# A change to a kernel

A Trainium2 kernel in raw Bass. Each change is traced through the code before it is run; then its result is given, and at the end why.

## The inputs

From the reference program:

~~~python
D_MODEL = 1024
BATCH = 1
SEQ = 256
DEPTH = 1
DEC_BATCH = 1
DEC_SEQ = 512
PAST_LEN = 128
HEAD_DIM = 64
N_Q_HEADS = 8
N_KV_HEADS = 2
GQA_GROUP = N_Q_HEADS // N_KV_HEADS
ATTN_WIDTH = N_Q_HEADS * HEAD_DIM
KV_WIDTH = N_KV_HEADS * HEAD_DIM
WINDOW = 128
BLOCK = 128
ROPE_DIM = HEAD_DIM // 4
ROPE_THETA = 500000.0
HYENA_WIDTH = D_MODEL // 2
HYENA_ORDER = 2
SHORT_CONV = 3
FILTER_EMB = 33
FILTER_HIDDEN = 64
N_DIRS = 2
FILTER_OUT = N_DIRS * HYENA_ORDER * HYENA_WIDTH
DECAY_PCT_SHORT = 0.3
DECAY_PCT_LONG = 1.5
DECAY_TARGET = 1e-2
DECAY_SHIFT = 0.05
D_FF = 4 * D_MODEL
NORM_EPS = 1e-6
Q_END = ATTN_WIDTH
K_END = Q_END + KV_WIDTH
V_END = K_END + KV_WIDTH
HY_END = V_END + (HYENA_ORDER + 1) * HYENA_WIDTH
IN_PROJ_WIDTH = HY_END + 2 * D_MODEL
NEG_INF = -1e30
kernel_name = 'hybrid_swa_hyena_adaln_encoder'
~~~

The reference program's inputs, by name, type and shape:

~~~text
x_prompt: float32 [1, 256, 1024]
x_sample: float32 [1, 512, 1024]
c_prompt: float32 [1, 1024]
c_sample: float32 [1, 1024]
w_ada: float32 [1, 1024, 6144]
b_ada: float32 [1, 6144]
norm1_g: float32 [1, 1024]
w_in: float32 [1, 1024, 4352]
attn_sink: float32 [1, 8]
conv_w: float32 [1, 3, 1536]
conv_b: float32 [1, 1536]
filt_w1: float32 [1, 33, 64]
filt_b1: float32 [1, 64]
filt_freq1: float32 [1, 64]
filt_w2: float32 [1, 64, 64]
filt_b2: float32 [1, 64]
filt_freq2: float32 [1, 64]
filt_w3: float32 [1, 64, 2048]
hyena_bias: float32 [1, 2, 512]
w_attn_o: float32 [1, 512, 1024]
w_hyena_o: float32 [1, 512, 1024]
w_out: float32 [1, 1024, 1024]
norm2_g: float32 [1, 1024]
w_up: float32 [1, 1024, 4096]
w_down: float32 [1, 4096, 1024]
w_ada_final: float32 [1024, 2048]
b_ada_final: float32 [2048]
final_g: float32 [1024]
~~~

## The kernel

This version passes the check below. Parts that the changes do not touch are left out, as marked.

~~~python
from contextlib import ExitStack
import concourse.bass as bass
from concourse import mybir
F32 = mybir.dt.float32
F32R = mybir.dt.float32r
ALU = mybir.AluOpType
ACT = mybir.ActivationFunctionType
P = 128
D = 1024
KD = D // P
TS, TP = 512, 256
T = TS + TP
NTB = T // P
# ... lines 14 to 17 left out
NJ = 4
# ... lines 19 to 42 left out
UNITS = ((0, 0, 2), (0, 2, 2), (1, 0, 4))
STEPS = [(u, r) for r in range(2) for u in range(3)]
LONG = [n for n, (u, _) in enumerate(STEPS) if UNITS[u][0] == 0]
ATT = [(qb, jh) for qb in range(NTB) for jh in range(2)]
ATT_ROWS = (0, 2, 1, 3)
MODS = 4
# ... lines 49 to 67 left out
def att_keys(qb):
    lo, hi = (0, 4) if qb < 4 else (4, 6)
    first, last = max(qb - 1, lo), min(qb + 1, hi - 1)
    return first, last - first + 1, P * (first - qb + 1)
def program(nc, a, out_T):
    with ExitStack() as ctx:
        def sem(name):
            return ctx.enter_context(nc.semaphore(name))
        def region(*layouts):
            def size(layout):
                total = 0
                for _, shape, _ in layout:
                    n = 1
                    for d in shape[1:]:
                        n *= d
                    total += n
                return total
            assert max(map(size, layouts)) == size(layouts[-1])
            got = []
            for layout in layouts[:-1]:
                with ExitStack() as e:
                    got.append([e.enter_context(nc.sbuf_tensor(*t)) for t in layout])
            got.append([ctx.enter_context(nc.sbuf_tensor(*t)) for t in layouts[-1]])
            return got
        def sb(name, shape, dt=F32):
            return ctx.enter_context(nc.sbuf_tensor(name, shape, dt))
# ... lines 94 to 102 stand in the diff
         (_, cb3, junk3, _, ring3, s3f, c_st),
         (cos, sin, rt, vtmp, S0, PT0, S1, PT1, _, mask, _),
         (_, rawF, rawFp),
         (gst, tabF_lo, tabF_hi, tabFp_hi, spec, cm, Z, tabI, tabIp, tabFp_lo, pc, _), (hid,)) = region(
            [("n0_h", [P, 2, T], F32), ("filt_arg", [P, T], F32), ("filt_h1", [64, T], F32), ("filt_h2_hilo", [P, T], F32R),
             ("filt_zh", [P, T], F32), ("filt_red", [P, T], F32), ("filt_turn", [P, T], F32),
             ("filt_tab", [P, 4, 2, 256], F32), ("filt_decay", [P, 4, 512], F32), ("filt_decay_p", [P, 2, 512], F32),
             ("filt_tab_p", [P, 4, P], F32)],
            [("r2_gap3", [P, 5 * T], F32), ("filt_w3_lo", [P, 2, D], F32R)],
            [("r2_gap4", [P, PK * T], F32), ("c_rows3", [P, 2, D], F32), ("dot_out3", [P, D], F32), ("r2_gap5", [P, PK * T], F32),
             ("dot_ring3", [P, D], F32), ("s3_sum", [P, PK * P], F32), ("c_st", [P, 2, 2, HALF], F32)],
            [("rope_cos", [P, T], F32), ("rope_sin", [P, T], F32), ("rope_rot", [P, T], F32),
# ... lines 115 to 123 left out
        (mraw_b,), (cb, ring, junk), (eo, eoT_hi, Y, yeo, yfull), (xT,) = region(
# ... lines 125 to 129 left out
        ((xT0, mraw), (_, w2s), (taps, fout, fE_a, fE_b, w3h), (w3s, _, w3), (xv, qk, V), (_, eoT_lo), (_, gin),
         (_, ring2, junk2, cb2), (wT, _, wX), (t4_hi, s1f, _, t1, t4_lo, t2, t3, s2f), (t_f2, _, t_f1, _, t_f3), (tmp, sqB, accB, tnB, hfB, yT, _)) = region(
# ... lines 132 to 150 left out
        NB = [(None, accA, None, hfA), (sqB, accB, tnB, hfB), (sqB, accB, tnB, hfB)]
# ... lines 152 to 163 left out
        S, PT = (S0, S1), (PT0, PT1)
        sc1 = sb("scale1_sum", [P, KD, 2])
        z_in, fw12 = fin[0:33, 0:T], fin[:, T:T + 64 + P]
# ... lines 167 to 170 left out
        es = sb("att_sinke", [P, 2, NJ])
        den = sb("att_den", [P, 2, NJ])
        rden = sb("att_rden", [P, 2, NJ])
        epsc = sb("eps", [P, 1])
        rs = sb("norm_rstd", [P, NTB])
        acc_ps = ctx.enter_context(nc.psum_tensor("acc_ps", [P, 2, 1024], F32))
        wk = ctx.enter_context(nc.psum_tensor("wk", [P, 2048], F32))
        c_d = nc.dram_tensor("c_spill", [16, P], F32).ap()
# ... lines 179 to 184 left out
        ld_vec, ld_filt, ld_w3, ld_filt2, ld_rope, ld_x2 = (
            sem(n) for n in ("ld_vec", "ld_filt", "ld_w3", "ld_filt2", "ld_rope", "ld_xback"))
        ld_x = [sem(f"ld_x{k}") for k in range(KD)]
        ld_mod = [sem(f"ld_mod_half{i}") for i in range(4 * MODS)]
        m_rows, m_turned = sem("mod_rows_done"), sem("mod_turned")
        ld_dot = [sem(f"ld_dot{i}") for i in range(3)]
        c_turned, c_row, c_saved, ld_c = (sem(n) for n in ("c_turned", "c_row", "c_saved", "ld_c"))
# ... lines 192 to 197 left out
        fm_ready, f_arg, f_sin = sem("fm_ready"), sem("f_arg"), sem("f_sin")
# ... lines 199 to 202 left out
        m_sum, m_out, sqrt_set = sem("mod_sum"), sem("mod_out"), sem("sqrt_set")
        n_sq, n_acc, n_ps, n_std, n_rstd, n_spread, n_t, n_hf, n_hi, n_lo = (
            sem(n) for n in ("n_sq", "n_acc", "n_ps", "n_std", "n_rstd", "n_spread", "n_t", "n_hf", "n_hi", "n_lo"))
# ... lines 206 to 252 left out
        p_first = [sum(att_keys(q)[1] for q, _ in ATT[:n]) for n in range(len(ATT))]
# ... lines 254 to 284 left out
        def mod_bank(g):
            return wk[:, 1024 + 512 * (g % 2):1536 + 512 * (g % 2)]
        def mod_piece(p):
            if p == 4 * MODS - 1:
                return mraw_c[:]
# ... lines 290 to 310 left out
        def w_last(m):
            return (whi[m], wlo[m]) if m < 2 else (wA[:, m - 2, 0], wA[:, m - 2, 1])
        def blocks(h):
            return range(4 * h, 4 + 2 * h)
        def last_sum(b):
            c = 1024 + 512 * (b - blocks(1)[0])
            return wk[:, c:c + 1]
# ... lines 318 to 341 left out
        def st_ps(q, j):
            c = 512 * ((7 * q + j) % 4)
            return wk[:, c:c + HALF]
# ... lines 345 to 355 left out
        def mod_load(q, p):
            if sum(MRING) <= p < 4 * MODS - 1:
                q.wait_ge(m_used, 2 * (p - sum(MRING)) + 2)
            g, i = divmod(p, 4)
            q.dma_start(mod_piece(p), w_adaP[g, :, 2 * i:2 * i + 2]).then_inc(ld_mod[p], 16)
        def x_load(q, k):
            q.dma_start(xT0[:, k], a["x_T"][:, k]).then_inc(ld_x[k], 16)
        @block.sync
        def _(sp):
            def weights(t):
                s = t % 2
                if t >= 2:
                    sp.wait_ge(hi_done, t - 1)
                    sp.wait_ge(lo_done, t - 1)
                sp.dma_start(raw[s][:], w_pre[t]).then_inc(landed[s], 16)
# ... lines 371 to 383 stand in the diff
            sp.dma_start(mask[:], a["t_mask"]).then_inc(ld_rope, 16)
            sp.wait_ge(n_hi, KD)
            sp.wait_ge(n_lo, KD)
            for dst, name in ((cos, "t_cos"), (sin, "t_sin")):
                sp.dma_start(dst[:], a[name]).then_inc(ld_rope, 16)
            def rope_swap(j):
                sp.wait_ge(acc_free[(T_Q + j) % 2], (T_Q + j) // 2 + 1)
                sp.wait_ge(rope_step, 1)
                if j:
                    sp.wait_ge(rope_done, j)
                for h in range(0, P, HD):
# ... lines 395 to 429 left out
            def up_weights(c, first=0):
                with sp.Fori(first, KD // 2) as i:
# ... lines 432 to 488 left out
                if m in Y_DVE:
                    nd += 1
                    sp.wait_ge(y_dve, nd)
                else:
                    na += 1
                    sp.wait_ge(y_act, KD + na)
                sp.dma_start(y_out(1, m), yT[:, m, half(1)]).then_inc(stored, 16)
            sp.wait_ge(stored, 16 * 2 * KD)
        @block.gpsimd
        def _(pool):
            pool.memset(ones[:], 1.0).then_inc(ones_set, 1)
# ... lines 500 to 506 stand in the diff
            pool.dma_start(w3[:], a["filt_w3"]).then_inc(ld_w3, 16)
            pool.dma_start(dec[:], a["t_decay_s"]).then_inc(ld_filt2, 16)
            pool.dma_start(ftab[:], a["t_filt_s"]).then_inc(ld_filt2, 16)
            pool.dma_start(dec_p[:], a["t_decay_p"]).then_inc(ld_filt2, 16)
            pool.dma_start(ftab_p[:], a["t_filt_p"]).then_inc(ld_filt2, 16)
            pool.wait_ge(m_used, KD * MODS)
            pool.wait_ge(c_saved, 16)
            pool.dma_start(cb[:].rearrange("p g n -> p (g n)"), c_d.rearrange("r n -> (r n)").partition_broadcast(P)).then_inc(ld_c, 16)
            pool.dma_start(pairs[0:1, :], a["hyena_bias"]).then_inc(ld_filt2, 16)
            def dot_load(n):
                if n >= 3:
# ... lines 518 to 523 left out
            for f, (g, r, kind, pq, kt) in enumerate(FU):
# ... lines 525 to 528 left out
                if kind == 1 and (g, kt) != (0, 0):
                    for k in range(2 - g):
                        if g == 0 and k == 0:
                            pool.wait_ge(spec_first, MODS + e // 2 + 1)
# ... lines 533 to 602 left out
            pool.wait_ge(c_saved, 16)
            pool.dma_start(cb2[:].rearrange("p g n -> p (g n)"), c_d.rearrange("r n -> (r n)").partition_broadcast(P)).then_inc(ld_c, 16)
            def late_loads(first, last):
                with pool.Fori(first // 2, last // 2) as i:
# ... lines 607 to 612 left out
            pool.dma_start(cb3[:].rearrange("p g n -> p (g n)"), c_d.rearrange("r n -> (r n)").partition_broadcast(P)).then_inc(ld_c, 16)
# ... lines 614 to 617 left out
        def _(pe):
            def gemm_k(slot, hi, lo, k, src, first, last):
                for i, (w, x) in enumerate(((hi, 0), (hi, 1), (lo, 0))):
                    for h in range(2):
                        mm = pe.matmul(acc_ps[:, slot, 512 * h:512 * h + HALF], w[:, k, :], src[:, x, k, HALF * h:HALF * h + HALF],
                                       start=(first and i == 0), stop=(last and i == 2))
# ... lines 624 to 644 left out
            def mod_row(g, k):
                p = 4 * g + k // 2
                if k % 2 == 0:
                    pe.wait_ge(ld_mod[p], 16)
                if (g, k) == (0, 0):
                    pe.wait_ge(cpad_done, 2)
                if (g, k) == (1, 0):
                    pe.wait_ge(c_row, 1)
                if k == 0 and g >= 2:
                    pe.wait_ge(m_out, 2 * (g - 1))
                pe.matmul(mod_bank(g)[32 * (k % 4):32 * (k % 4) + 32], cpad[:, k, :], mod_piece(p)[:, k % 2, :],
                          start=(k < 4), stop=(k >= KD - 4)).then_inc(m_used, 1)
            def mod_turn(g):
                pe.wait_ge(m_rows, g + 1)
                for j in range(4):
                    c = 512 * (g % 3) + P * j
                    mm = pe.matmul(mod_bank(g)[:, 2 * j:2 * j + 2], mrow[:, c:c + P], vT[:, V_SEL:V_SEL + 2], start=True, stop=True)
                mm.then_inc(m_turned, 1)
            def warm(n, to=wk[:, 1024:1280]):
                for _ in range(n):
                    pe.matmul(to, ident, ones[:].rearrange("p (o n) -> p o n", o=1).broadcast_to([P, 2, P]),
                              start=True, stop=True)
            def turn_c():
                pe.wait_ge(cact_done, 1)
                pe.matmul(wk[0:16, 1536:1536 + P], cact[:], ident, start=True, stop=True).then_inc(c_turned, 1)
            def norm_sum(q, h=0):
                pe.wait_ge(n_acc, KD if q == 0 else KD + 16 * (q - 1) + KD * h + KD)
                c = 0 if q == 0 else 1024
                for b in range(NTB) if q == 0 else blocks(h):
                    mm = pe.matmul(wk[:, c + b:c + b + 1], NB[q][1][:, P * b:P * b + P], ones[:, 0:1], start=True, stop=True)
                mm.then_inc(n_ps, 1)
            def norm_spread(q, h=0):
                pe.wait_ge(n_rstd, 1 if q == 0 else 2 * q + h)
                for b in range(NTB) if q == 0 else blocks(h):
                    c = P * b
                    mm = pe.matmul(wk[:, c:c + P], rs[:, b:b + 1].broadcast_to([P, P]), ident,
# ... lines 681 to 693 left out
            def filt_mlp(layer):
                for c0, L in GROUPS:
                    if layer == 0:
                        mm = pe.matmul(acc_ps[0:64, 0, c0:c0 + L], fw12[0:33, 0:64], z_in[:, c0:c0 + L], start=True, stop=True)
                    else:
                        mm = pe.matmul(acc_ps[:, 1, c0:c0 + L], fw12[:, 64:64 + P], h1[:, c0:c0 + L], start=True, stop=True)
                mm.then_inc(fm_ready, 1)
            def filt_unit(f):
# ... lines 702 to 711 left out
                if kind == 0:
                    for j in range(2):
# ... lines 714 to 719 left out
                        for i, w in enumerate((w3h, w3l)):
                            mm = pe.matmul(wk[:, c + 512 * j:c + 512 * j + 512], zst[:, times],
                                           w[:, p, 512 * r:512 * r + 512], start=(i == 0), stop=(i == 1))
                else:
# ... lines 724 to 726 left out
                    if g == 0 and q == 0:
                        for j in range(2):
                            mm = pe.matmul(wk[:, c + 512 * j:c + 512 * j + 512], tab[:, 2 * p, j, 0:P], taps[:, p, j, :],
                                           start=True, stop=True)
                    elif g == 0:
                        for kt in range(2):
                            for j in range(2):
                                mm = pe.matmul(wk[:, c + 512 * kt:c + 512 * kt + 512],
                                               tab[:, 2 * p + 1, j, P * kt:P * kt + P], taps[:, p, 2 + j, :],
                                               start=(j == 0), stop=(j == 1))
                    for odd in range(2 if g else 0):
                        for j in range(n_e):
                            mm = pe.matmul(wk[:, c + 512 * odd:c + 512 * odd + 512],
                                           tab[:, 2 * p + odd, j, P * q:P * q + P], taps[:, p, (2 * r if g else 0) + odd * n_e + j, :],
                                           start=(j == 0), stop=(j == n_e - 1))
                mm.then_inc(f_ready, 1)
            def first(s, k):
                if k == 0:
                    pe.wait_ge(hi_done, s + 1)
                    pe.wait_ge(lo_done, s + 1)
                    pe.wait_ge(f_step, (1, 7)[s])
                pe.wait_ge(n_hi, k + 1)
                pe.wait_ge(n_lo, k + 1)
# ... lines 750 to 785 stand in the diff
            mod_turn(3)
            for k in range(4, KD - 1):
                first(1, k - 2)
                first(0, k)
            first(1, KD - 3)
            first(0, KD - 1)
            first(1, KD - 2)
            first(1, KD - 1)
            def turn_v():
                pe.wait_ge(acc_free[T_V % 2], T_V // 2 + 1)
                pe.wait_ge(f_free, len(FU) - 1)
                for b in range(NTB):
                    mm = pe.transpose(wk[:, P * b:P * b + P], vtmp[:, P * b:P * b + P], ident)
# ... lines 799 to 804 left out
            def scores(n):
                qb, jh = ATT[n]
                first, nk, _ = att_keys(qb)
                for i, r in enumerate(ATT_ROWS):
# ... lines 809 to 811 left out
                    pe.matmul(wk[:, c:c + P * nk], qk[h, j, P * qb:P * qb + P], qk[h, 4, P * first:P * (first + nk)],
                              start=True, stop=True).then_inc(s_ready, 1)
            def turned(n):
                nk = att_keys(ATT[n][0])[1]
                pe.wait_ge(s_norm, n + 1)
                for kb in range(nk):
                    c = take("turned", n, kb)
                    for j in range(NJ):
                        mm = pe.transpose(wk[:, c + P * j:c + P * j + P], S[n % 2][:, j, P * kb:P * kb + P], ident)
                    mm.then_inc(p_ready, 1)
            def values(n):
                first, nk, _ = att_keys(ATT[n][0])
                done = p_first[n]
                c = take("values", n, 0)
                for kb in range(nk):
                    pe.wait_ge(p_copied, done + kb + 1)
                    for kv in range(2):
                        mm = pe.matmul(wk[HD * kv:HD * kv + HD, c:c + 256], V[:, first + kb, HD * kv:HD * kv + HD],
                                       PT[n % 2][:, kb, 256 * kv:256 * kv + 256], start=(kb == 0), stop=(kb == nk - 1))
                mm.then_inc(o_ready, 1)
            def turn(n):
                g, _, nct = UNITS[STEPS[n][0]]
                pe.wait_ge(fold_done, n + 1)
                for e in range(2):
# ... lines 836 to 842 left out
                    for i, row in enumerate(rows):
                        mm = pe.transpose(wk[:, c + P * i:c + P * i + P], row, ident)
                    mm.then_inc(turn_ready, 1)
            def forward(n):
                g, _, nct = UNITS[STEPS[n][0]]
# ... lines 848 to 850 left out
                if g == 0:
                    for b in range(4):
# ... lines 853 to 855 left out
                        for i, (tab, v) in enumerate(terms):
                            mm = pe.matmul(wk[:, c:c + 512], tab[:, b, :], v[:, cols], start=(i == 0), stop=(i == 2))
                        mm.then_inc(fwd_ready, 1)
                    return
                for b in range(4):
                    c = take("forward", n, b)
                    ks, x = b // 2, b % 2
                    for d in range(2):
# ... lines 864 to 867 left out
                        for i, (w, y) in enumerate(((0, 0), (0, 1), (1, 0))):
                            mm = pe.matmul(wk[:, c + 256 * d:c + 256 * d + 256], tabs[w], v[y], start=(i == 0), stop=(i == 2))
                    mm.then_inc(fwd_ready, 1)
            def inverse(n):
                g, _, nct = UNITS[STEPS[n][0]]
# ... lines 873 to 875 left out
                for ct in range(nct):
# ... lines 877 to 886 left out
                    for o, terms in parts:
                        for i, (w, x) in enumerate(terms):
                            mm = pe.matmul(wk[:, c + o:c + o + P], w, x, start=(i == 0), stop=(i == 1))
# ... lines 890 to 943 left out
            def up(c, first=0):
                with pe.Fori(first, KD // 2) as i:
# ... lines 946 to 1031 left out
            up(0, first=1)
# ... lines 1033 to 1072 left out
        def _(act_e):
            act_e.dma_start(fin[:], a["filt_in"]).then_inc(ld_filt, 16)
            act_e.dma_start(sink[:], a["attn_sink"].partition_broadcast(P)).then_inc(ld_rope, 16)
            def split_w(t, s=None, count=None, to=None, used=None):
                s = t % 2 if s is None else s
                act_e.wait_ge(landed[s], landed_at[t] if count is None else count)
                if used is not None:
                    act_e.wait_ge(acc_ready, used)
                elif count is not None or t >= 2:
                    act_e.wait_ge(acc_ready, uses_to(t - 2))
                act_e.activation(whi[s][:] if to is None else to[0], raw[s][:], ACT.Copy).then_inc(hi_done, 1)
            def split_third():
                act_e.wait_ge(landed[0], landed_at[2])
                act_e.wait_ge(m_used, KD * MODS)
                act_e.activation(w2s[:, 0], raw[0][:], ACT.Copy).then_inc(hi_done, 1)
            def split_out_w(m):
                split_w(T_OUT + m, to=[w[:] for w in w_out(m)], used=A_OUT)
            def square(k):
                act_e.wait_ge(ld_x[k], 16)
                if k >= 2:
                    act_e.wait_ge(n_acc, k - 1)
                act_e.activation(sqA[:, k % 2], xT0[:, k, :], ACT.Square).then_inc(n_sq, 1)
# ... lines 1095 to 1100 left out
            def norm_std(q, h=0):
                act_e.wait_ge(n_ps, 1 if q == 0 else 2 * q + h)
                c = 0 if q == 0 else 1024
                b = slice(0, NTB) if q == 0 else slice(blocks(h)[0], blocks(h)[-1] + 1)
                act_e.activation(rs[:, b], wk[:, c + b.start:c + b.stop], ACT.Sqrt, bias=epsc[:, 0:1], scale=1.0 / D).then_inc(n_std, 1)
# ... lines 1106 to 1114 left out
            def norm_hi(k):
                act_e.wait_ge(n_hf, k + 1)
                act_e.activation(act[:, 0, k, :], hfA[:, k % 2, :], ACT.Copy).then_inc(n_hi, 1)
            def norm2_out(h, k):
                e = KD * h + k
                act_e.wait_ge(n_t, KD + e + 1)
                if k >= 2:
                    act_e.wait_ge(n_lo, KD + e - 1)
                act_e.activation(hfB[:, k % 2, half(h)], tnB[:, k % 2, half(h)], ACT.Identity,
                                 bias=modT[:, SH2 + k, h:h + 1], scale=asc[:, 1, k, h:h + 1]).then_inc(n_hf, 1)
                act_e.wait_ge(n_hf, KD + e + 1)
                act_e.activation(act[:, 0, k, half(h)], hfB[:, k % 2, half(h)], ACT.Copy).then_inc(n_hi, 1)
            def y_half(h, k):
                act_e.wait_ge(n_t, 3 * KD + KD * h + k + 1)
                act_e.activation(yT[:, k, half(h)], yT[:, k, half(h)], ACT.Identity,
                                 bias=modT[:, SHF + k, h:h + 1], scale=asc[:, 2, k, h:h + 1]).then_inc(y_act, 1)
# ... lines 1131 to 1176 stand in the diff
            split_third()
            act_e.wait_ge(f_arg, 2)
            act_e.activation(zh[:], fb[:], ACT.Sin).then_inc(f_sin, 1)
            act_e.wait_ge(f_sin, 2)
            act_e.activation(zst[:], zh[:], ACT.Copy).then_inc(z_hi, 1)
            def filt_start():
                for i, src in enumerate((w3s[:], w3[:, 0:1024])):
                    act_e.wait_ge(w3_sum, i + 1)
                    act_e.activation(w3h[:, i], src, ACT.Copy).then_inc(w3_hi, 1)
            def filt_even(f):
                g, _, kind, _, q = FU[f]
                if kind == 0 or (g, q) == (0, 1):
# ... lines 1189 to 1191 left out
                act_e.activation(fE[f % 2 if g else 0][:], wk[:, fu_col(f):fu_col(f) + 512], ACT.Copy).then_inc(f_even, 1)
            def expo(n):
# ... lines 1194 to 1196 left out
                act_e.activation(es[:, b], sd[:, b], ACT.Exp).then_inc(s_es, 1)
# ... lines 1198 to 1200 left out
            def shares(n):
# ... lines 1202 to 1205 left out
                for j in range(NJ):
                    last = act_e.activation(S[b][:, j, 0:P * nk], S[b][:, j, 0:P * nk], ACT.Copy, scale=rden[:, b, j:j + 1])
                last.then_inc(s_norm, 1)
            def turned_out(n):
                nk = att_keys(ATT[n][0])[1]
                for kb in range(nk):
                    c = bank("turned", n, kb)
                    act_e.wait_ge(p_ready, p_first[n] + kb + 1)
                    act_e.activation(PT[n % 2][:, kb, :], wk[:, c:c + 512], ACT.Copy).then_inc(p_copied, 1)
            def values_out(n):
# ... lines 1216 to 1218 left out
                act_e.activation(qk[:, 2 * jh:2 * jh + 2, P * qb:P * qb + P], wk[:, c:c + 256].rearrange("p (j n) -> p j n", j=2),
                                 ACT.Copy).then_inc(o_copied, 1)
            def turn_out(n):
                for e in range(2):
# ... lines 1223 to 1226 left out
                    act_e.activation(eoT_hi[:, 512 * e:512 * e + 512], wk[:, c:c + 512], ACT.Copy).then_inc(turn_copied, 1)
            def tables_hi():
                act_e.wait_ge(rope_done, 5)
                act_e.wait_ge(ld_fwd, 64)
                act_e.activation(tabF_hi[:], rawF[:], ACT.Copy).then_inc(tab_hi, 1)
                act_e.activation(tabFp_hi[:], rawFp[:], ACT.Copy).then_inc(tab_hi, 1)
            def cosines_out(n):
# ... lines 1234 to 1236 left out
                for kb in range(2):
# ... lines 1238 to 1243 left out
                    act_e.activation(pc[:, kb, :], wk[:, c:c + 512], ACT.Copy).then_inc(pc_copied, 1)
            def inverse_out(n):
                for h in range(2):
# ... lines 1247 to 1250 left out
                    act_e.activation(yeo[:, 512 * h:512 * h + 512], wk[:, c:c + 512], ACT.Copy).then_inc(inv_copied, 1)
# ... lines 1252 to 1255 left out
            def split_out(k):
# ... lines 1257 to 1259 left out
                act_e.activation(act[:, 0, k, :], src, ACT.Copy).then_inc(sp_hi, 1)
            run = {"scores": expo, "turn": turn_out, "inverse": inverse_out, "forward": cosines_out}
            for t in range(T_MERGE):
# ... lines 1263 to 1272 left out
                if t < T_V:
                    act_e.activation(halves(qk[:, t, :]), src, ACT.Copy).then_inc(acc_free[s], 1)
                elif t == T_V:
                    act_e.activation(halves(vtmp[:]), src, ACT.Copy).then_inc(acc_free[s], 1)
# ... lines 1277 to 1285 left out
                if t == T_HY:
                    act_e.wait_ge(v_turned, 1)
                    act_e.activation(V[:].rearrange("p b n -> p (b n)"), wk[:, 0:T], ACT.Copy).then_inc(v_rows, 1)
                if t == T_MERGE - 1:
                    split_out(KD - 1)
                if t:
                    split_w(t + 2)
# ... lines 1293 to 1320 left out
            for m in range(KD):
                act_e.wait_ge(mg_done, m + 1)
                act_e.activation(hid[:, 0, m, :], tmp[:, 2, :] if m % 2 else sqB[:], ACT.Copy).then_inc(mg_hi, 1)
                if m + 2 < KD:
                    gates_back(m + 2)
                split_w(T_MERGE + m + 2)
            for u, (h, m) in enumerate(PART_ORDER):
                if u == 0:
                    act_e.activation(rs[:, 0:1], epsc[:], ACT.Sqrt).then_inc(sqrt_set, 1)
                if u < KD - 2:
                    split_out_w(u + 2)
                act_e.wait_ge(acc_free[u % 2], A_OUT // 2 + u // 2 + 1)
                square_half(1, u, h, m)
                if u == KD:
# ... lines 1335 to 1344 stand in the diff
                norm2_out(1, k)
            def up(c):
                with act_e.Fori(0, KD // 2) as i:
                    for s in range(2):
                        u = c * 8 + i * 2 + s
                        act_e.wait_ge(acc_ready, A_MLP + 1 + c * 16 + i * 2 + s)
                        split_w(T_MLP + 2 + c * 16 + i * 2 + s, s, (landed_base + 2 + c * 8 + i) * 16)
                        act_e.activation(halves(tmp[:, s, :]), acc(s), ACT.Relu)\
                            .then_inc(acc_free[s], 1)
                        act_e.wait_ge(up_sq, u + 1)
                        act_e.activation(hid[:, 0, bass.ds(i * 2 + s, 1), :].rearrange("p o n -> p (o n)"),
                                         hfB[:, s, :], ACT.Copy).then_inc(hid_hi, 1)
            def op_high(r, j):
# ... lines 1358 to 1369 left out
                act_e.activation(st_weight(j)[0], st_source(j), ACT.Copy).then_inc(op_hi, 1)
            def down_high(hc, m):
# ... lines 1372 to 1376 left out
                act_e.activation(st_weight(ST_DOWN[m % 3])[0], quarter(m % 4), ACT.Copy).then_inc(sd_hi, 1)
            def first_copy(q):
# ... lines 1379 to 1381 left out
                act_e.activation(c_block(2), st_ps(q, 0), ACT.Copy).then_inc(st_p1, 1)
            def hidden(q, b):
# ... lines 1384 to 1391 left out
                act_e.activation(hid_block(q, b, 0), c_block(b), ACT.Copy).then_inc(h4_hi, 1)
            def t_high(n, src, dst):
                act_e.wait_ge(t_step, n)
                act_e.activation(dst, src[:], ACT.Copy).then_inc(t_hi, 1)
            up(0)
            for u in range(KD):
                if u < KD - 2:
                    split_w(T_MLP + KD + 2 + u, u % 2, 16 * (landed_base + 6 + u // 2))
# ... lines 1400 to 1459 left out
            for s in range(2):
                act_e.wait_ge(st_mm, 7 * q + (2, 4)[s])
                split_w(T_MLP + 16 + s, s, 16 * (landed_base + 9))
                hidden(q, 1 + s)
            hidden(q, 3)
            for u, (h, m) in enumerate(PART_ORDER):
                if u < KD - 2:
# ... lines 1467 to 1469 left out
                    split_w(t, u % 2, 16 * (landed_base + (t - T_MLP) // 2 + 1), to=w_last(u + 2), used=A_MLP + 16)
                act_e.wait_ge(acc_free[u % 2], A_MLP // 2 + KD + 1 + u // 2)
                square_half(2, u, h, m)
                if u == KD:
                    norm_std(2, 0)
                    act_e.wait_ge(asc_done, 4)
                if u == 2 * KD - 1:
                    act_e.wait_ge(n_ps, 5)
                    act_e.activation(rs[:, blocks(1)[0]:NTB], wk[:, 1024:2048].rearrange("p (b n) -> p b n", n=512)[:, :, 0],
                                     ACT.Sqrt, bias=epsc[:, 0:1], scale=1.0 / D).then_inc(n_std, 1)
# ... lines 1480 to 1485 left out
        def _(dve):
            def split_w(t, s=None, count=None, to=None):
                s = t % 2 if s is None else s
                dve.wait_ge(landed[s], landed_at[t] if count is None else count)
                dve.wait_ge(hi_done, t + 1)
                hi, lo = (whi[s][:], wlo[s][:]) if to is None else to
                dve.tensor_tensor(lo, raw[s][:], hi, ALU.subtract).then_inc(lo_done, 1)
            def split_out_w(m):
                split_w(T_OUT + m, to=[w[:] for w in w_out(m)])
            def norm_acc(k):
                dve.wait_ge(n_sq, k + 1)
                if k == 0:
                    dve.tensor_copy(accA[:], sqA[:, 0]).then_inc(n_acc, 1)
                else:
                    dve.wait_ge(n_acc, k)
                    dve.tensor_tensor(accA[:], accA[:], sqA[:, k % 2], ALU.add).then_inc(n_acc, 1)
# ... lines 1502 to 1510 left out
            def norm_rstd(q, h=0):
                dve.wait_ge(n_std, 1 if q == 0 else 2 * q + h)
                b = slice(0, NTB) if q == 0 else slice(blocks(h)[0], blocks(h)[-1] + 1)
                dve.reciprocal(rs[:, b], rs[:, b]).then_inc(n_rstd, 1)
# ... lines 1515 to 1520 left out
            def norm_t(k):
                if k == 0:
                    dve.wait_ge(n_spread, 1)
                dve.tensor_tensor(xT0[:, k], xT0[:, k], wk[:, 0:T], ALU.mult).then_inc(n_t, 1)
# ... lines 1525 to 1527 left out
            def t_half(q, h, k):
# ... lines 1529 to 1535 left out
                dve.tensor_tensor(dst, xT[:, k, half(h)], wk[:, half(h)], ALU.mult).then_inc(n_t, 1)
            def lo_half(h, k):
                dve.wait_ge(n_hi, KD + KD * h + k + 1)
                dve.tensor_tensor(act[:, 1, k, half(h)], hfB[:, k % 2, half(h)], act[:, 0, k, half(h)], ALU.subtract).then_inc(n_lo, 1)
# ... lines 1540 to 1571 left out
            dve.wait_ge(ld_vec, 16)
# ... lines 1573 to 1578 left out
            def arg_first(layer):
                h = slice(0, P if layer else 64)
                dve.wait_ge(fm_ready, layer + 1)
                steps[0] += 1
                src = acc_ps[h, layer, 0:T]
                ins = dve.tensor_scalar(fa[h], src, vT[h, V_F + 2 * layer:V_F + 2 * layer + 1],
                                        vT[h, V_F + 2 * layer + 1:V_F + 2 * layer + 2], ALU.add, ALU.mult)
                ins.then_inc(f_step, 1)
                dve.wait_ge(f_step, steps[0])
            def arg_turns(layer):
                h = slice(0, P if layer else 64)
                chain(dve.tensor_scalar(fk[h], fa[h], 0.5 / PI, MAGIC, ALU.mult, ALU.add))
                chain(dve.tensor_scalar(fk[h], fk[h], MAGIC, None, ALU.subtract))
            def arg_rest(layer):
                h = slice(0, P if layer else 64)
                if layer == 1:
                    dve.wait_ge(f_sin, 1)
                for part, src in ((TWO_PI_A, fa), (TWO_PI_B, fb)):
                    chain(dve.scalar_tensor_tensor(fb[h], fk[h], -part, src[h], ALU.mult, ALU.add))
            def arg_clamp(layer):
# ... lines 1599 to 1615 stand in the diff
            mod_out(0)
            norm_t(1)
            split_w(0)
            norm_lo(0)
# ... lines 1620 to 1625 stand in the diff
            norm_t(4)
# ... lines 1627 to 1632 stand in the diff
            mod_out(3)
            norm_t(7)
            arg_rest(1)
            norm_lo(6)
            norm_lo(7)
            arg_clamp(1)
            split_w(2, to=(w2s[:, 0], w2s[:, 1]))
            def w3_pair():
                dve.wait_ge(ld_w3, 16)
                dve.tensor_tensor(w3s[:], w3[:, 0:1024], w3[:, 1024:2048], ALU.add).then_inc(w3_sum, 1)
                dve.tensor_tensor(w3[:, 0:1024], w3[:, 0:1024], w3[:, 1024:2048], ALU.subtract).then_inc(w3_sum, 1)
            def w3_low():
# ... lines 1645 to 1648 left out
            def filt_out(f):
# ... lines 1650 to 1653 left out
                if kind == 0:
# ... lines 1655 to 1659 left out
                    dve.tensor_tensor(taps[:, p, m0:m0 + 2, :].rearrange("p m n -> p (m n)"),
                                      wk[:, fu_col(f):fu_col(f) + 1024], d[:, 2 * q:2 * q + 2, :].rearrange("p m n -> p (m n)"),
                                      ALU.mult).then_inc(f_free, 1)
                    return
                if g == 0 and q == 0:
# ... lines 1665 to 1667 left out
                    b = wk[:, fu_col(f) + 512:fu_col(f) + 1024]
# ... lines 1669 to 1677 left out
                if g == 0:
                    dve.wait_ge(f_free, f)
                    for kt, even in enumerate((fE[1][:], fE[0][:])):
                        if e:
                            dve.wait_ge(f_stored[(e + kt - 2) % 4], 16 * ((e + kt - 2) // 4 + 1))
                        odd = wk[:, fu_col(f) + 512 * kt:fu_col(f) + 512 * kt + 512]
                        dve.tensor_tensor(spec_out(e + kt)[:, kt, :], odd, even, ALU.add)
                        a0, a1 = (even, odd) if p == 0 else (odd, even)
                        last = dve.tensor_tensor(spec_out(e + kt)[:, 1 - kt, :], a0, a1, ALU.subtract)
# ... lines 1687 to 1691 left out
                odd = wk[:, fu_col(f) + 512:fu_col(f) + 1024]
# ... lines 1693 to 1696 left out
            def conv_sides(t):
# ... lines 1698 to 1700 left out
                for i, (_, a, b) in enumerate(PIECES):
# ... lines 1702 to 1704 left out
                for i, (_, a, b) in enumerate(PIECES):
                    a = a + 1 if a in (0, TS) else a
                    dve.wait_ge(cv_part, 3 * m + 1 + i)
                    last = dve.scalar_tensor_tensor(xv[:, m, a - 1:b - 1], acc_piece(s, a, b),
# ... lines 1709 to 1717 left out
            def softmax_in(n):
                qb, jh = ATT[n]
                _, nk, m0 = att_keys(qb)
                b = n % 2
                if n >= 2:
                    dve.wait_ge(p_ready, sum(att_keys(q)[1] for q, _ in ATT[:n - 1]))
                for i, j in enumerate(ATT_ROWS):
                    c = bank("scores", n, i)
                    dve.wait_ge(s_ready, NJ * n + i + 1)
                    dve.tensor_tensor_reduce(S[b][:, j, 0:P * nk], wk[:, c:c + P * nk], mask[:, m0:m0 + P * nk],
# ... lines 1728 to 1732 left out
            def softmax_out(n):
# ... lines 1734 to 1737 left out
                dve.tensor_tensor(den[:, b], den[:, b], es[:, b], ALU.add).then_inc(s_den, 1)
# ... lines 1739 to 1741 left out
            def products_long(n):
                m = 2 * LONG.index(n)
                tan = [vT[:, V_ROT + i:V_ROT + i + 1] for i in range(4)]
                for kb in range(2):
                    c = bank("forward", n, 2 * kb + 1)
                    q = wk[:, c:c + 512].rearrange("p (o n) -> p o n", o=2)
# ... lines 1748 to 1772 left out
            def products(n):
# ... lines 1774 to 1780 left out
                for b in range(4):
# ... lines 1782 to 1787 left out
                    src = wk[:, c:c + 512].rearrange("p (d n) -> p d n", d=2)
# ... lines 1789 to 1795 left out
            def turn_low(n):
                for e in range(2):
                    c = bank("turn", n, e)
                    dve.wait_ge(turn_copied, 2 * n + e + 1)
                    dve.tensor_tensor(eoT_lo[:, 512 * e:512 * e + 512], wk[:, c:c + 512], eoT_hi[:, 512 * e:512 * e + 512],
# ... lines 1801 to 1823 left out
            for t in range(T_MERGE):
# ... lines 1825 to 1832 left out
                if t:
                    split_w(t + 2)
# ... lines 1835 to 1858 left out
            for m in range(KD):
# ... lines 1860 to 1870 left out
                if m < KD - 1:
                    split_w(T_MERGE + m + 2)
                dve.wait_ge(mg_hi, m + 1)
                dve.tensor_tensor(hid[:, 1, m, :], mg, hid[:, 0, m, :], ALU.subtract).then_inc(mg_lo, 1)
                if m == KD - 1:
                    split_w(T_MERGE + m + 2)
            def residual(s, m, gate, before):
                if before is not None:
                    dve.wait_ge(acc_free[s], before)
                for g, a, b in PIECES:
                    row = xT[:, bass.ds(m, 1), a:b].rearrange("p o n -> p (o n)")
                    last = dve.scalar_tensor_tensor(
                        row, acc_piece(s, a, b), modT[:, bass.ds(gate + m, 1), g:g + 1].rearrange("p o n -> p (o n)"),
                        row, ALU.mult, ALU.add)
                last.then_inc(acc_free[s], 1)
            def residual_group(s, m, gate, h):
                row = xT[:, m, half(h)]
                dve.scalar_tensor_tensor(row, acc_ps[:, s, half(h)], modT[:, gate + m, h:h + 1], row, ALU.mult, ALU.add)\
                    .then_inc(acc_free[s], 1)
            dve.wait_ge(ld_x2, 16)
            dve.wait_ge(dot_done, 2 * DOTS_OUT)
            norm_scale(1)
            for u, (h, m) in enumerate(PART_ORDER):
                dve.wait_ge(acc_ready, A_OUT + u + 1)
# ... lines 1895 to 1914 stand in the diff
                    lo_half(1, k - 1)
            lo_half(1, KD - 1)
            dve.wait_ge(ld_c, 32)
            def late_dot(first, i, s):
                n = first + i * 2 + s
                dve.wait_ge(ld_dot[s], 16 * LATE_DOT[s] + 16 + 16 * (first // 2 + i))
                dve.wait_ge(late_done, n + 1)
                for g in range(2):
                    dve.wait_ge(dot_done, 2 * DOTS_OUT + g + 2 * n)
                    dve.tensor_tensor_reduce(junk2[:], ring2[:, s], cb2[:, g], 1.0, 0.0, ALU.mult, ALU.add,
                                             dacc[:, g:g + 1]).then_inc(dot_done, 1)
# ... lines 1926 to 1929 left out
            def up(c, dots=None):
                with dve.Fori(0, KD // 2) as i:
                    for s in range(2):
                        u = c * 8 + i * 2 + s
                        split_w(T_MLP + 2 + c * 16 + i * 2 + s, s, (landed_base + 2 + c * 8 + i) * 16)
# ... lines 1935 to 1988 left out
            def st_residual(hc, m):
# ... lines 1990 to 1995 left out
                for g, a, b in PIECES:
                    last = dve.scalar_tensor_tensor(xT[:, m, a:b], acc_piece(s, a, b), modT[:, G2 + m, g:g + 1],
# ... lines 1998 to 2021 left out
            for u in range(KD):
                dve.wait_ge(acc_ready, A_MLP + KD + 1 + u)
                residual(u % 2, u, G2, A_MLP // 2 - 3 + u // 2)
                if u < KD - 2:
                    split_w(T_MLP + KD + 2 + u, u % 2, 16 * (landed_base + 6 + u // 2))
# ... lines 2027 to 2164 left out
            split_w(T_MLP + 16, 0, 16 * (landed_base + 9))
# ... lines 2166 to 2169 left out
            split_w(T_MLP + 17, 1, 16 * (landed_base + 9))
# ... lines 2171 to 2173 left out
            for u, (h, m) in enumerate(PART_ORDER):
# ... lines 2175 to 2178 left out
                if u < KD - 2:
                    t = T_MLP + 16 + u + 2
                    split_w(t, u % 2, 16 * (landed_base + (t - T_MLP) // 2 + 1), to=w_last(u + 2))
                if u <= KD:
                    acc_half(2, u, h)
                if u == KD:
                    norm_rstd(2, 0)
# ... lines 2186 to 2189 left out
            norm_rstd(2, 1)
# ... lines 2191 to 2259 left out
def laid_out(inputs):
# ... lines 2261 to 2288 left out
    h["filt_in"] = np.concatenate([z, w12], axis=1)
    h["filt_w3"] = np.concatenate([w3, w3], axis=0)
    ada = np.concatenate([np.asarray(inputs["w_ada"])[0], np.asarray(inputs["w_ada_final"])], axis=1)
    rows = [np.concatenate([ada[:, P * (m + 2 * g):P * (m + 2 * g + 2)] for m in (SH1, SC1)], axis=1) for g in range(MODS)]
# ... lines 2293 to 2320 left out
~~~

## The check

Each version is built for the chip and then run in the instruction-level simulator with its race detector on. The run must end, and the outputs must be finite and agree with the reference within bounds. A version can fail by a data race, a semaphore race, a deadlock, NaN or inf, wrong values, a read of memory that it has not written, or a refusal by the build. The simulator fills memory that was never written with NaN and refuses most reads of bytes that still belong to an earlier tile.

## Change 1, to the kernel above

~~~diff
--- before.py
+++ after.py
@@ -94,9 +94,9 @@
         raw = [sb(f"w_raw{i}", [P, KD, P]) for i in range(2)]
         whi = [sb(f"w_hi{i}", [P, KD, P], F32R) for i in range(2)]
         wlo = [sb(f"w_lo{i}", [P, KD, P], F32R) for i in range(2)]
-        (sqA, accA, _, mraw_c, fin, _, crow, mrow), (wA,), (act,) = region(
+        (sqA, accA, _, mraw_c, _, fin, _, crow, mrow), (wA,), (act,) = region(
             [("n0_sq", [P, 2, T], F32), ("n0_acc", [P, T], F32), ("act_gap", [P, 3 * T], F32), ("mod_raw_c", [P, 2, 512], F32),
-             ("filt_in", [64, T + 64 + P], F32), ("act_gap2", [P, 7 * T - 64 - 2 * P - 1024], F32), ("c_turned", [16, P], F32), ("mod_rows", [P, 2 * T], F32)],
+             ("act_gap2", [P, 6 * T - 1024], F32), ("filt_in", [64, T + 64 + P], F32), ("act_gap3", [P, T - 64 - 2 * P], F32), ("c_turned", [16, P], F32), ("mod_rows", [P, 2 * T], F32)],
             [("w_down_hilo", [P, 6, 2, KD, P], F32R)],
             [("act_hilo", [P, 2, KD, T], F32R)])
         ((hfA, fa, h1, zst, zh, fb, fk, ftab, dec, dec_p, ftab_p), (_, w3l),
@@ -371,13 +371,10 @@
             sp.dma_start(vT[:], a["vec"]).then_inc(ld_vec, 16)
             for k in range(0, KD, 2):
                 x_load(sp, k)
-            for p in (1, 3):
-                mod_load(sp, p)
+            mod_load(sp, 1)
             weights(0)
-            for p in (5, 7):
-                mod_load(sp, p)
             weights(1)
-            for p in range(9, 4 * MODS, 2):
+            for p in range(5, 4 * MODS, 2):
                 mod_load(sp, p)
             weights(2)
             weights(3)
@@ -500,7 +497,7 @@
             pool.memset(epsc[:], EPS).then_inc(ones_set, 1)
             for k in range(1, KD, 2):
                 x_load(pool, k)
-            for p in range(0, 4 * MODS, 2):
+            for p in (0, 2, 3, *range(4, 4 * MODS, 2)):
                 mod_load(pool, p)
             for p in range(sum(MRING), 4 * MODS):
                 pool.wait_ge(ld_mod[p], 16)
@@ -750,36 +747,34 @@
                 mm = gemm_k(s, whi[s], wlo[s], k, act, k == 0, k == KD - 1)
                 if k == KD - 1:
                     mm.then_inc(acc_ready, 1)
+            pe.wait_ge(ld_vec, 16)
+            turn_c()
             pe.wait_ge(ld_filt, 16)
             filt_mlp(0)
-            pe.wait_ge(ld_vec, 16)
-            turn_c()
             pe.wait_ge(ones_set, 2)
-            for k in range(2, 6):
+            for k in range(2, KD - 1):
                 pe.wait_ge(n_acc, k)
-                if k == 3:
-                    pe.wait_ge(f_sin, 1)
-                    filt_mlp(1)
-                else:
-                    warm(2)
-            for k in range(2):
-                mod_row(0, k)
+                warm(2)
             norm_sum(0)
-            for k in range(2, KD):
+            for k in range(KD):
                 mod_row(0, k)
             norm_spread(0)
             mod_turn(0)
-            for k in range(KD):
+            for k in range(4):
+                mod_row(1, k)
+            pe.wait_ge(f_sin, 1)
+            filt_mlp(1)
+            for k in range(4, KD):
                 mod_row(1, k)
             first(0, 0)
             mod_turn(1)
             first(0, 1)
-            first(1, 0)
             for k in range(KD):
                 mod_row(2, k)
-            first(1, 1)
+            first(1, 0)
             mod_turn(2)
             first(0, 2)
+            first(1, 1)
             for k in range(KD):
                 mod_row(3, k)
             first(0, 3)
@@ -1131,46 +1126,41 @@
             act_e.wait_ge(ld_vec, 16)
             act_e.activation(csig[:], vT[:, V_C:V_C + 16], ACT.Sigmoid).then_inc(csig_done, 1)
             act_e.wait_ge(ones_set, 2)
-            act_e.activation(es[:, 0, 0:1], epsc[:], ACT.Sin)
+            act_e.activation(rs[:, 0:1], epsc[:], ACT.Sqrt).then_inc(sqrt_set, 1)
+            act_e.wait_ge(c_turned, 1)
+            act_e.activation(crow[0:16], wk[0:16, 1536:1536 + P], ACT.Copy).then_inc(c_row, 1)
+            act_e.wait_ge(c_row, 1)
+            act_e.dma_start(c_d, crow[0:16]).then_inc(c_saved, 16)
             def mod_rows(g):
                 act_e.wait_ge(m_used, KD * g + KD)
                 if g == 3:
                     act_e.wait_ge(m_turned, 1)
                 act_e.activation(mrow[:, 512 * (g % 3):512 * (g % 3) + 512], mod_bank(g), ACT.Copy).then_inc(m_rows, 1)
-            square(0)
-            square(1)
-            act_e.wait_ge(c_turned, 1)
-            act_e.activation(crow[0:16], wk[0:16, 1536:1536 + P], ACT.Copy).then_inc(c_row, 1)
-            act_e.wait_ge(c_row, 1)
-            act_e.dma_start(c_d, crow[0:16]).then_inc(c_saved, 16)
-            square(2)
-            square(3)
+            for k in range(KD):
+                square(k)
+            act_e.wait_ge(sqrt_set, 1)
+            norm_std(0)
+            act_e.activation(es[:, 0, 0:1], epsc[:], ACT.Sin)
+            split_w(0)
+            mod_rows(0)
+            split_w(1)
             act_e.wait_ge(f_arg, 1)
             act_e.activation(h1[:], fb[0:64, :], ACT.Sin).then_inc(f_sin, 1)
-            for k in range(4, KD):
-                square(k)
-            act_e.activation(rs[:, 0:1], epsc[:], ACT.Sqrt).then_inc(sqrt_set, 1)
-            act_e.wait_ge(sqrt_set, 1)
-            norm_std(0)
-            mod_rows(0)
-            split_w(0)
             norm_h(0)
             norm_hi(0)
             norm_h(1)
             norm_hi(1)
             mod_rows(1)
-            split_w(1)
             norm_h(2)
             norm_hi(2)
+            mod_rows(2)
             norm_h(3)
-            mod_rows(2)
             norm_hi(3)
             norm_h(4)
             norm_hi(4)
+            mod_rows(3)
             norm_h(5)
-            mod_rows(3)
             norm_hi(5)
-            act_e.activation(es[:, 0, 0:1], epsc[:], ACT.Sin)
             for k in range(6, KD):
                 norm_h(k)
                 norm_hi(k)
@@ -1335,10 +1325,10 @@
                     act_e.wait_ge(sqrt_set, 2)
                     norm_std(1, 0)
                     act_e.wait_ge(asc_done, 2)
+                if u >= KD:
+                    norm2_out(0, u - KD)
                 if u == 2 * KD - 1:
                     norm_std(1, 1)
-                if u >= KD:
-                    norm2_out(0, u - KD)
                 if KD <= u < KD + 2:
                     split_w(T_MLP + u - KD, u % 2, 16 * (landed_base + 1), used=A_OUT + u + 1)
             for k in range(KD):
@@ -1599,17 +1589,13 @@
                 h = slice(0, P if layer else 64)
                 chain(dve.scalar_tensor_tensor(fb[h], fk[h], -TWO_PI_C, fb[h], ALU.mult, ALU.add))
                 dve.tensor_scalar(fb[h], fb[h], 3.1415925, -3.1415925, ALU.min, ALU.max).then_inc(f_arg, 1)
+            for k in range(KD):
+                norm_acc(k)
             arg_first(0)
             arg_turns(0)
-            norm_acc(0)
+            norm_rstd(0)
             arg_rest(0)
-            norm_acc(1)
             arg_clamp(0)
-            for k in range(2, KD):
-                norm_acc(k)
-            arg_first(1)
-            norm_rstd(0)
-            arg_turns(1)
             norm_t(0)
             dve.wait_ge(ba1_done, 1)
             dve.wait_ge(c_saved, 16)
@@ -1620,6 +1606,7 @@
             norm_t(2)
             norm_lo(1)
             mod_out(1)
+            arg_first(1)
             split_w(1)
             norm_t(3)
             norm_lo(2)
@@ -1627,6 +1614,7 @@
             norm_lo(3)
             mod_out(2)
             norm_t(5)
+            arg_turns(1)
             norm_lo(4)
             norm_t(6)
             norm_lo(5)
@@ -1895,20 +1883,20 @@
                 residual_group(u % 2, m, G1, h)
                 if u < KD - 2:
                     split_out_w(u + 2)
-                if u <= KD or u == 2 * KD - 1:
+                if u <= KD:
                     acc_half(1, u, h)
                 if u == KD:
                     norm_rstd(1, 0)
                 if u >= KD:
                     t_half(1, 0, u - KD)
-                if KD < u < 2 * KD - 1:
+                if u > KD:
                     acc_half(1, u, h)
                 if u > KD:
                     lo_half(0, u - KD - 1)
                 if KD < u <= KD + 2:
                     split_w(T_MLP + u - KD - 1, (u - 1) % 2, 16 * (landed_base + 1))
+            lo_half(0, KD - 1)
             norm_rstd(1, 1)
-            lo_half(0, KD - 1)
             for k in range(KD):
                 t_half(1, 1, k)
                 if k:
~~~

### Trace

**1. Hunks.**
- Region layout: `fin` moves behind `act_gap2`; `act_gap3` is new.
- SP: `mod_load(3)` leaves, and `weights(0)`/`weights(1)` come earlier.
- Pool: piece 3 joins its list.
- PE: `turn_c` comes first; `norm_sum(0)` precedes all rows of g=0; `filt_mlp(1)` goes between `mod_row(1,3)` and `mod_row(1,4)`; `first(1,0)` and `first(1,1)` are later.
- ACT start: the Sqrt preload is first, `crow` is early, the squares are contiguous, and `h1` comes after `split_w(1)`.
- ACT late: `norm2_out(0, 7)` comes before `norm_std(1,1)`.
- DVE start: all `norm_acc` first, `arg_first(1)` after `mod_out(1)`, `arg_turns(1)` after `norm_t(5)`.
- DVE late: `acc_half(1,15)` comes after `t_half(1,0,7)`, and `lo_half(0,7)` before `norm_rstd(1,1)`.

**2. Layout arithmetic, T=768.** The new sum is 2T+T+3T+1024+(6T-1024)+(T+192)+(T-320)+128+2T = 16T, equal to `act_hilo` (2·8·T). Nine names meet nine entries. The assert `max(map(size, layouts)) == size(layouts[-1])` holds. The offsets are sqA 0..2T, accA 2T..3T, mraw_c 6T..6T+1024, fin 12T..13T+192, crow 14T-128..14T, mrow 14T..16T. Only `fin` moved.

**3. Does an act write hit `fin` while it is needed?** `act[:, 1, k]` starts at (8+k)T, so `norm_lo(4)` covers `z_in` and `norm_lo(5)` covers `fw12` and `crow`. `z_in` is read by `filt_mlp(0)`; `fw12` is read by both layers. On DVE, `arg_first(1)` waits `fm_ready` 2 and comes before both writes, so all reads are over. The `fin` DMA landed before them through `ld_filt`. `crow` is read by the DMA to `c_d`, and DVE waits `c_saved` 16 before `mod_out(0)`.

**4. Remaining overlays.** `norm_hi(0..2)` overwrites sqA and accA. It follows `norm_std(0)` on `n_ps`, which follows `n_acc` 8 and the sum's read of accA. mraw_c lies under hi 6 and hi 7; `mod_rows(3)` waits `m_used` 32 before `norm_h(5)`. mrow lies under lo 6 and lo 7; DVE's `mod_out(3)` precedes `norm_lo(6)`. Its wait is left out, but its place relative to those writes is unchanged.

**5. Loads.** SP issues 1, 5, 7, 9, 11, 13, 15; Pool issues 0, 2, 3, 4, 6, 8, 10, 12, 14. Each of the 16 pieces is loaded once, on its own `ld_mod[p]`. PE waits that semaphore at even k, so the issuing queue does not matter. `MRING` and the piece slots are left out; the wait in `mod_load` uses p alone, and PE uses the pieces in the same order as before. `weights(0)` and `weights(1)` take no wait because t<2. `weights(2)` waits `hi_done` 1 and `lo_done` 1, from `split_w(0)` on ACT and DVE.

**6. Does the start deadlock?** PE `turn_c` needs `ld_vec` and `cact_done`; ACT gives `csig` before waiting `c_turned`. `filt_mlp(0)` gives `fm_ready` 1. ACT square(k) waits `n_acc` k-1 and DVE norm_acc(k) waits `n_sq` k+1. At k=0,1 ACT is free; at k=4 it needs the third accumulation, which needs square 2; at k=7 it needs six. PE's warm loop waits `n_acc` 2..6. `norm_sum(0)` waits 8, then `norm_std`, then `n_std` 1 for `norm_rstd(0)`. The chain closes forwards.

**7. Could `f_sin` be circular?** PE stands at `filt_mlp(1)` with `m_used` 12. ACT must pass `split_w(0)`, `mod_rows(0)` (`m_used` 8, met), `split_w(1)` (landed, no PE wait) and `f_arg` 1. DVE reaches `arg_clamp(0)` after `norm_rstd(0)`, with no wait on mod rows. Thus `f_sin` 1 arrives. The SP loads ahead of `weights(2)` may wait for `m_used`, but none of these steps needs `weights(2)`.

**8. Middle trips.** ACT runs norm_h(0), norm_hi(0), norm_h(1), norm_hi(1), then `mod_rows(1)` waiting 16, which PE supplies after `filt_mlp(1)`. PE `first(0,0)` needs `hi_done` 1, `lo_done` 1, `f_step` 1, `n_hi` 1 and `n_lo` 1; DVE gives the last by `norm_lo(0)`, ahead of `mod_out(1)`. `mod_turn(1)` needs `m_rows` 2 and then feeds `mod_out(1)`. PE `first(0,1)` needs `n_lo` 2, also ahead of `mod_out(1)`.

`mod_row(2,0)` needs `m_out` 2. `first(1,0)` needs `f_step` 7 and `lo_done` 2, and DVE does `arg_first(1)` and `split_w(1)` next. `mod_turn(2)` needs `m_rows` 3 from ACT after `norm_hi(2)`, with `m_used` 24 already met. Then `first(0,2)` and `first(1,1)` need at most `n_hi` 3 and `n_lo` 3. ACT's `mod_rows(3)` waits 32 after `norm_hi(4)`, and `mod_row(3)` on PE needs `m_out` 4 besides its pieces' `ld_mod`. `norm_lo(3)` precedes `mod_out(2)`, and ACT did norm_hi(3) before norm_h(4). No cycle appears. The lines inside `norm_h` are left out.

**9. Is `f_step` 7 still `arg_first(1)`?** `arg_first(0)` is 1, turns 2 and 3, rest 4 and 5, clamp's chained step 6, `arg_first(1)` 7, taking one increment per `chain`, whose body is left out. The order of these is unchanged, so `first(1,0)` cannot overwrite slot 1 early. `arg_rest(1)` still waits `f_sin` 1 before rewriting fb.

**10. PSUM.** `turn_c` uses bank 3 of wk and `warm` bank 2. `mod_row(1,0)` waits `c_row` 1 before bank 3. `norm_sum(0)` uses bank 0 while ACT copies bank 3. `norm_spread(0)` uses banks 0 and 1 while ACT reads bank 2 in `mod_rows(0)`. `filt_mlp(1)` writes slot 1 of `acc_ps`, so DVE's read of it meets only `first(0,k)` in slot 0 or wk writes. Interrupting g=1 with another bank is harmless: the Trainium skill's PSUM page limits `first_mm`'s clearing to the output's bank and quadrants.

**11. PE coverage.** `first(0,k)` runs 0,1,2,3 then 4..7. `first(1,k)` runs 0,1, then k-2 = 2,3,4, then 5,6,7. Each appears once and in order, so start and stop are right.

**12. Small ACT operands.** The early Sqrt into `rs[:, 0:1]` follows `ones_set` 2, and `norm_std(0)` follows `sqrt_set` 1. The Sin preload writes es from epsc; es has no reader until attention.

**13. Second norm.** At u=15 ACT's `norm2_out(0,7)` waits `n_t` 16 and `n_lo` 14. DVE gives `n_t` 16 by `t_half(1,0,7)`, now before `acc_half`, and `n_lo` 14 by `lo_half(0,5)` at u=14. Then `acc_half(1,15)` brings `n_acc` to 24 for `norm_sum(1,1)`, and ACT reaches `norm_std(1,1)`. DVE `lo_half(0,7)` needs `n_hi` 16, which `norm2_out(0,7)` gave before that. `norm_rstd(1,1)` comes afterwards. `acc_half` still runs exactly once per u: u≤8 first branch, u>8 second. The PE lines here are left out; nothing shown makes them feed `norm2_out(0,7)` after `norm_sum(1,1)`.

**14. Weighing.** No fault was found. The riskiest new access is `norm_lo(5)` writing over the moved `fw12`; `dve.wait_ge(fm_ready, layer + 1)` in `arg_first(1)` closes it. Residual doubt rests with the left-out `norm_h`, `mod_piece` and PE tail. The forecast is a pass.

Verdict before the run: it passes the check (chance of passing: 88 in 100).

### Result

The version passed the check. It also gave the right result on a Trainium2 chip.

## Why change 1 passed

A near version failed with a data race:

~~~text
RaceCondition: Single-core race (core 0)
WRITE(act_hilo) without proper synchronization with prior op READ(filt_in) which is PE instruction #43, but this WRITE is only synchronized with PE instructions through #37.
Prior Instruction I-918 :  PE Matmult out=[dt.float32@acc_ps_set+1536:[[2048, 128], [1, 256]]] in=[dt.float32@filt_h1_set+512:[[768, 64], [1, 256]], dt.float32@filt_in_set+832:[[960, 64], [1, 128]]] start_tensor_calc=True stop_tensor_calc=True tile_size=(64, 128) tile_position=(0, 0)  update:S[fm_ready]++1
[cut]
~~~

From that version to this one:

~~~diff
--- before.py
+++ after.py
@@ -95,7 +95,7 @@
         whi = [sb(f"w_hi{i}", [P, KD, P], F32R) for i in range(2)]
         wlo = [sb(f"w_lo{i}", [P, KD, P], F32R) for i in range(2)]
-        (sqA, accA, _, mraw_c, fin, _, crow, mrow), (wA,), (act,) = region(
+        (sqA, accA, _, mraw_c, _, fin, _, crow, mrow), (wA,), (act,) = region(
             [("n0_sq", [P, 2, T], F32), ("n0_acc", [P, T], F32), ("act_gap", [P, 3 * T], F32), ("mod_raw_c", [P, 2, 512], F32),
-             ("filt_in", [64, T + 64 + P], F32), ("act_gap2", [P, 7 * T - 64 - 2 * P - 1024], F32), ("c_turned", [16, P], F32), ("mod_rows", [P, 2 * T], F32)],
+             ("act_gap2", [P, 6 * T - 1024], F32), ("filt_in", [64, T + 64 + P], F32), ("act_gap3", [P, T - 64 - 2 * P], F32), ("c_turned", [16, P], F32), ("mod_rows", [P, 2 * T], F32)],
             [("w_down_hilo", [P, 6, 2, KD, P], F32R)],
             [("act_hilo", [P, 2, KD, T], F32R)])
~~~

The most fragile place is the storage under `fin`, because the change moves `filt_mlp(1)` and `arg_first(1)` later.

In the old layout `fin` spans elements 5632 to 6592, and `fw12` lies at 6400 to 6592. That is inside `act[:, 1, 0]` (6144 to 6912), the output of `norm_lo(0)`. The kernel before the change was protected by `arg_first(1)`, whose `fm_ready` wait stood ahead of `norm_t(0)`. Now `norm_lo(0)` comes before `arg_first(1)`.

The near version kept the old layout, and its message shows the result. PE #43 reads `filt_in_set+832`, which is 768+64, the layer-1 weights. The write was ordered only through PE #37. Counting PE matmuls, with two groups and six spreads inferred, puts `mod_turn(0)`'s last at 37 and `filt_mlp(1)`'s last at 43. The writer is therefore likely `norm_lo(0)`, after `mod_out(0)`; the message does not name its instruction.

The new gap puts `fin` at 12T to 13T+192, under the outputs of `norm_lo(4)` and `norm_lo(5)`. Both follow `dve.wait_ge(fm_ready, layer + 1)` in `arg_first(1)`, and that semaphore is raised by the last matmul reading `fw12`. The rule, that a write to shared bytes must be ordered after the last read, comes from the message; the offsets come from the code.

The trace in hindsight. The forecast was right. Steps 2 and 3 decided it: they place `fin` at 12T, find `norm_lo(4)` and `norm_lo(5)` as the writers over it, and close both with the `fm_ready` wait. Step 14 names the same access as the riskiest.

One clause of step 10 is false, without effect on the verdict: `norm_sum(0)` does not run while ACT copies bank 3. ACT copies `crow` before `square(0)`, and `norm_sum(0)` waits `n_acc` 8, so that copy is over by then. The recount confirms 16T in all, `m_used` 12 at `filt_mlp(1)`, `f_step` 7, and `n_t` 16, `n_lo` 14 and `n_acc` 24 in step 13.

The trace did not work out that the old layout would race under the new order. Steps 4, 5, 8, 9 and 13, among others, rested partly on left-out lines: the wait in `mod_out`, `MRING`, `norm_h`, `chain`, and the PE tail. The simulator pass settles those doubts for this version in the simulator; the separate chip run gave the right result.

To carry over. When a consumer is moved later in a kernel whose buffers share bytes, compute which slices of the later tensor cover each of its inputs, and check that every such write follows a wait on that consumer's last read.
